# A change to a kernel

A Trainium2 kernel in Tile. Each change is traced through the code before it is run; then its result is given, and at the end why.

## The inputs

From the reference program:

~~~python
D_MODEL = 1024
BATCH = 1
SEQ = 256
DEPTH = 2
CHUNK = 64
N_MIXERS = 2
N_SSD_LAYERS = (DEPTH + 1) // 2
N_ATTN_LAYERS = DEPTH // 2
EPS = 1e-6
SSD_EXPAND = 2
SSD_D_INNER = SSD_EXPAND * D_MODEL
SSD_HEAD_DIM = 64
SSD_HEADS = SSD_D_INNER // SSD_HEAD_DIM
SSD_GROUPS = 4
SSD_HEADS_PER_GROUP = SSD_HEADS // SSD_GROUPS
SSD_STATE = 128
SSD_CONV = 4
SSD_CONV_CH = SSD_D_INNER + 2 * SSD_GROUPS * SSD_STATE
SSD_IN = SSD_D_INNER + SSD_CONV_CH + SSD_HEADS
ATTN_HEADS = 8
ATTN_HEAD_DIM = D_MODEL // ATTN_HEADS // 2
ATTN_V_DIM = 2 * ATTN_HEAD_DIM
ATTN_IN = 3 * D_MODEL
ROPE_THETA = 500000.0
ROPE_DIM = ATTN_HEAD_DIM // 4
Q_BLOCK = 128
D_FF = 2816
FFN_CONV = 3
N_A = DEPTH // 2
N_B = DEPTH - N_A
MEM_LEN = 256
MEM_HEADS = 4
MEM_HEAD_DIM = D_MODEL // 8
MEM_WIDTH = MEM_HEADS * MEM_HEAD_DIM
CONV_DIM = D_MODEL
CONV_WIDTH = 3
FOX_HEADS = 8
FOX_HEAD_DIM = D_MODEL // FOX_HEADS
FOX_WIDTH = FOX_HEADS * FOX_HEAD_DIM
D_FF_2 = ((8 * D_MODEL // 3 + 255) // 256) * 256
def setup_inputs(seed=0):
    out = dict(first_inputs(seed))
    for name, value in second_inputs(seed + 1).items():
        if name != "x":
            out[name + "_2"] = value
    return out
def setup_inputs(seed=0):
    import zlib
    import numpy as np
    out = dict(_drawn_inputs(seed))
    spreads = {}
    factors = {'ssd_conv_b': 2.775,
     'attn_q_norm_g': 2.885,
     'attn_k_norm_g': 2.957,
     'attn_lk1': 3.189,
     'attn_lk2': 5.004,
     'attn_subln_g': 3.048,
     'ffn_conv_b': 3.653,
     'ffn_norm_2': 4.304,
     'mix_norm_2': 2.909,
     'mem_norm_2': 8.0,
     'kv_norm_2': 8.0,
     'final_norm_2': 2.731}
    for name, (base, spread) in spreads.items():
        noise = np.random.default_rng([zlib.crc32(name.encode()), seed]).standard_normal(out[name].shape)
        drawn = base * np.exp(spread * noise) if base else spread * noise
        out[name] = __import__('jax').numpy.asarray(drawn.astype(out[name].dtype))
    for name, factor in factors.items():
        out[name] = (out[name] * factor).astype(out[name].dtype)
    return out
~~~

## The kernel

This version passes the check below. Parts that the changes do not touch are left out, as marked.

~~~python
import math
from contextlib import ExitStack
import numpy as np
import concourse.bass as bass
import concourse.tile as tile
from concourse import mybir
from concourse.masks import make_identity
F32 = mybir.dt.float32
F32R = mybir.dt.float32r
BF16 = mybir.dt.bfloat16
I32 = mybir.dt.int32
AF = mybir.ActivationFunctionType
ALU = mybir.AluOpType
AX = mybir.AxisListType
S = 256
D = 1024
KD = 8
KF = 22
NEG = -1e30
LINE = 64
LAMBDA_INIT = 0.8 - 0.6 * math.exp(-0.3)
INV_FREQ = (1.0, 0.1939227432012558, 0.03760603070259094, 0.007292664609849453,
# ... lines 23 to 27 left out
ROUND = 12582912.0
PI_IN = 3.1415925
COLS = (
    ("nm0", 8), ("nm1", 8), ("nf0", 8), ("nf1", 8), ("ssdn", 16),
    ("f00", 8), ("f01", 8), ("f10", 8), ("f11", 8), ("mx0", 8), ("mx1", 8),
    ("memn", 8), ("kvn", 8), ("fin", 8),
    ("cw0", 24), ("cw1", 24), ("cw2", 24), ("cw3", 24), ("cb", 24),
    ("qg2", 1), ("kg2", 1), ("dtb", 1), ("alog", 1), ("bf", 1), ("subln", 1),
    ("ac0", 8), ("ac1", 8), ("ac2", 8),
# ... lines 37 to 39 left out
COL = {}
NCOL = 0
# ... lines 42 to 44 left out
ROWS = (("dskip", 32), ("qg", 64), ("kg", 64), ("lq1", 64), ("lk1", 64), ("lq2", 64),
        ("lk2", 64), ("invf", 8))
ROW = {}
NROW = 0
# ... lines 49 to 52 left out
    def __init__(self, mv, i):
        self.mv, self.i = mv, i
    def __getitem__(self, at):
        _, k, *rest = at
        if isinstance(k, slice):
            ap = self.mv.span(k.start, k.stop)[:, :, self.i]
        else:
            ap = self.mv[k][:, self.i]
        return ap[:, rest[0]] if rest else ap
class Moving:
    def __init__(self, net, pool, n, tag, base, near):
        self.off = []
        o = 0
        for k in range(n):
            o += ((LINE if k in near else 3 * LINE) - base - o * 4) % 256 // 4
            self.off.append(o)
            o += 2 * S
        self.flat = net.t(pool, [128, o], F32R, tag)
    def __getitem__(self, k):
        o = self.off[k]
        return self.flat[:, o:o + 2 * S].rearrange("p (t s) -> p t s", t=2)
    def span(self, a, b):
        o = self.off[a]
        assert self.off[b - 1] == o + (b - 1 - a) * 2 * S
        return self.flat[:, o:o + (b - a) * 2 * S].rearrange("p (k t s) -> p k t s", t=2, s=S)
    def parts(self):
        return Part(self, 0), Part(self, 1)
class Net:
    def __init__(self, ctx, tc, I, out):
# ... lines 82 to 85 left out
        pool = lambda name, bufs, **k: ctx.enter_context(tc.tile_pool(name=name, bufs=bufs, **k))
# ... lines 87 to 130 left out
        self.rv = self.t(c, [128, NROW], F32, "rv")
        nc.sync.dma_start(out=self.rv, in_=I["rv"].to_broadcast([128, NROW]))
        self.ident = self.t(c, [128, 128], F32, "ident")
        make_identity(nc, self.ident)
# ... lines 135 to 137 left out
        for p in (0, 32):
            nc.vector.tensor_copy(out=self.sel[p:p + 32], in_=self.ident[p:p + 32, p:p + 32])
        self.ones = self.t(c, [128, 128], F32, "ones")
        nc.vector.memset(self.ones, 1.0)
        self.onesr = self.t(c, [128, 128], F32R, "onesr")
        nc.vector.tensor_copy(out=self.onesr, in_=self.ones)
    def spawn(self, gen, delay=0.0, limit=99):
        self.waiting.append((gen, delay, limit))
        self.admit()
    def admit(self):
        while self.waiting and len(self.active) < self.waiting[0][2]:
            gen, delay, _ = self.waiting.pop(0)
            self.uid += 1
            self.active.append([self.now + delay, gen, self.uid])
    def resume(self):
        self.active.sort(key=lambda a: (a[0], a[2]))
        a = self.active[0]
        d = next(a[1], None)
        if d is None:
            self.active.remove(a)
            self.admit()
        else:
            a[0] = max(self.now, a[0]) + d
    def adv(self, us):
        self.now += us
        while self.active and min(a[0] for a in self.active) <= self.now:
            self.resume()
    def drain(self):
        while self.active:
            self.now = max(self.now, min(a[0] for a in self.active))
            self.resume()
    def col(self, name, j=0, n=1, p=128):
        o = COL[name] + j
        return self.cv[0:p, o:o + n]
    def row(self, name):
        o, n = ROW[name]
        return self.rv[:, o:o + n]
    def t(self, pool, shape, dt=F32, tag=None):
        self.uid += 1
        name = f"{tag}_{self.uid}"
        n = math.prod(shape[1:])
        per = LINE // (2 if dt == BF16 else 4)
        if n % per == 0:
            return pool.tile(shape, dt, tag=tag, name=name)
        flat = pool.tile([shape[0], -(-n // per) * per], dt, tag=tag, name=name)[:, :n]
        if len(shape) == 2:
            return flat
        dims = "abcd"[:len(shape) - 1]
        return flat.rearrange(f"p ({' '.join(dims)}) -> p {' '.join(dims)}",
                              **dict(zip(dims, shape[1:])))
    def psum(self, pool, tag):
        return self.t(pool, [128, 512], F32, tag)
    def load(self, src, n):
        raw = self.t(self.wr, [128, 2048], F32, "wr")
        self.nc.sync.dma_start(out=raw[:, :n], in_=src)
        return raw
    def load_tiles(self, src, j, nt):
        raw = self.t(self.wr, [128, 2048], F32, "wr")
        self.nc.sync.dma_start(
            out=raw[:, :nt * 1024].rearrange("p (t c) -> p t c", t=nt),
            in_=src[j:j + nt].rearrange("t p c -> p t c"))
        return raw
    def split(self, raw, c0, n):
        nc = self.nc
        hi = self.t(self.wh, [128, 1024], F32R, "wh")
        lo = self.t(self.wh, [128, 1024], F32R, "wl")
        nc.scalar.activation(out=hi[:, :n], in_=raw[:, c0:c0 + n], func=AF.Copy)
        self.cnt += 1
        pool = self.share and self.cnt % self.share == 0 and (self.norm is None or self.norm.done)
        eng = nc.gpsimd if pool else nc.vector
        eng.tensor_tensor(out=lo[:, :n], in0=raw[:, c0:c0 + n],
                          in1=hi[:, :n].bitcast(F32), op=ALU.subtract)
        return hi, lo
    def mm3(self, ps, wh, wl, xh, xl, first, last):
        mm = self.nc.tensor.matmul
        mm(ps, lhsT=wh, rhs=xh, start=first, stop=False)
        mm(ps, lhsT=wh, rhs=xl, start=False, stop=False)
        mm(ps, lhsT=wl, rhs=xh, start=False, stop=last)
    def tile_T(self, ps, hi, lo, c0, nk, xh, xl, k0=0, KT=KD):
        for k in range(nk):
            c = c0 + k * 128
            self.mm3(ps, hi[:, c:c + 128], lo[:, c:c + 128], xh[:, k0 + k], xl[:, k0 + k],
                     k0 + k == 0, k0 + k == KT - 1)
            self.adv(0.325)
    def tile_out(self, ps, hi, lo, nk, yy, k0, KT, rot):
        for i in range(nk):
            k = (i + rot) % nk
            w = slice(k * 128, k * 128 + 128)
            y = yy[k0 + k]
            self.mm3(ps[:, :S], hi[:, w], lo[:, w], y[:, 0], y[:, 1], k0 + i == 0,
                     k0 + i == KT - 1)
            self.adv(0.325)
    def evac(self, fn):
        self.deferred.append(fn)
        if len(self.deferred) > self.hold and self.norm is not None:
            self.norm.force()
        if self.norm is None or self.norm.done:
            self.flush()
    def flush(self):
        if self.norm is not None:
            self.norm.force()
        fns, self.deferred = self.deferred, []
        for fn in fns:
            fn()
    def lin_T(self, src, j0, ntiles, evac, xh, xl, raw=None, late=False):
        for j in range(0, ntiles, 2):
            nt = min(2, ntiles - j)
            raw = self.load_tiles(src, j0 + j, nt) if raw is None else raw
            if late and j == 0 and nt == 2:
# ... lines 247 to 279 left out
        def ev():
            for b in range(2):
                evac(b, ps[b])
        self.evac(ev)
    def lin_out(self, src, pieces, yy, scale, after, early=0, ready=None,
                rot=0):
        KT = sum(pieces)
        ps = {}
        def part(m, i):
            if i == 0:
                ps[m] = self.psum(self.psA, "psA")
            k0, n = sum(pieces[:i]), pieces[i]
            raw = self.load(src[m][:, k0 * 128:(k0 + n) * 128], n * 128)
            cut = [n] if n <= 8 else [n - n // 2, n // 2]
            q = 0
            for c in cut:
                hi, lo = self.split(raw, q * 128, c * 128)
                self.tile_out(ps[m], hi, lo, c, yy, k0 + q, KT, rot if i else 0)
                q += c
        while ready is not None and len(ready) < pieces[0]:
            self.now = max(self.now, min(a[0] for a in self.active))
            self.resume()
        for m in range(early):
# ... lines 303 to 311 left out
    def make_norm(self, gname, split=True, sq="act", pool=None, base=64):
        return Norm(self, gname, split, sq, self.xp if pool is None else pool, base)
    def square(self, out, x, eng):
        if eng == "act":
            self.nc.scalar.activation(out=out, in_=x, func=AF.Square)
        else:
            e = self.nc.gpsimd if eng == "pool" else self.nc.vector
            e.tensor_tensor(out=out, in0=x, in1=x, op=ALU.mult)
    def rsqrt(self, v, n, pool=None):
        r = self.t(self.sm if pool is None else pool, [128, 8], F32,
                   "rs" if pool is None else "rsk")
        self.nc.gpsimd.tensor_tensor(out=r[:, :n], in0=v, in1=self.mhalf[:, :n], op=ALU.pow)
        return r
    def mulR(self, out, ps, R, nt=2, scale=None):
        parts = [(out, ps, nt)] if not isinstance(ps, list) else [
            (out[:, i:i + 1], p, 1) for i, p in enumerate(ps)]
        for o, p, n in parts:
            p = p[:, :n * S].rearrange("p (t s) -> p t s", t=n)
            if scale is None:
                self.nc.vector.tensor_tensor(out=o, in0=p, in1=self.bc(R, n), op=ALU.mult)
            else:
                self.nc.vector.scalar_tensor_tensor(out=o, in0=p, scalar=scale,
                                                    in1=self.bc(R, n), op0=ALU.mult, op1=ALU.mult)
    def bc(self, ap, n):
        return ap.unsqueeze(1).to_broadcast([128, n, ap.shape[-1]])
class Norm:
    def __init__(self, net, gname, split, sq, pool, base):
        self.n, self.g, self.split = net, gname, split
        self.done = False
        self.sq = sq
        self.keep = None
        self.wait = 5.0
        self.acc = net.t(net.s2, [128, S], F32, "nacc")
        if split:
            self.xh, self.xl = Moving(net, pool, KD, "xx", base, (0,)).parts()
    def step(self, k, x=None):
        n, nc = self.n, self.n.nc
        x = self.n.X[:, k] if x is None else x
        if self.split:
            self.scale(k, x)
        self.add(k, x)
    def add(self, k, x):
# ... lines 354 to 357 left out
        else:
            sq = n.t(n.sm, [128, S], F32, "sq")
            n.square(sq, x, self.sq if self.split or k < KD - 1 else "dve")
            if self.split or k < KD - 1:
                eng = nc.gpsimd if k < KD - 1 else nc.vector
                eng.tensor_tensor(out=self.acc, in0=self.acc, in1=sq, op=ALU.add)
            else:
# ... lines 365 to 367 left out
    def scale(self, k, x):
        n, nc = self.n, self.n.nc
        g = n.col(self.g, k)
        nc.scalar.activation(out=self.xh[:, k], in_=x, func=AF.Copy, scale=g)
        nc.vector.scalar_tensor_tensor(out=self.xl[:, k], in0=x, scalar=g,
                                       in1=self.xh[:, k].bitcast(F32),
                                       op0=ALU.mult, op1=ALU.subtract)
    def chain(self):
        n, nc = self.n, self.n.nc
        ps = n.psum(n.psM, "psM")
        for b in range(2):
            for i, p in enumerate(self.parts):
                nc.tensor.matmul(ps[:, b:b + 1], lhsT=p[:, b * 128:b * 128 + 128],
                                 rhs=n.ones[:, 0:1], start=i == 0,
                                 stop=i == len(self.parts) - 1)
        n.now += 0.85
# ... lines 384 to 387 left out
        if self.split:
# ... lines 389 to 391 left out
            nc.vector.tensor_tensor(out=rl[:, 0:2], in0=self.rN[:, 0:2],
                                    in1=rh[:, 0:2].bitcast(F32), op=ALU.subtract)
            parts = [(n.t(n.s2, [128, S], F32R, "dg"), r, n.onesr)
                     for r in (rh.bitcast(F32), rl)]
        else:
            parts = [(n.t(n.s2, [128, S], F32, "dg"), self.rN, n.ones)]
        for b in range(2):
            c = slice(b * 128, b * 128 + 128)
# ... lines 400 to 407 left out
        ps = n.psum(n.psM, "psM")
        for i, (dg, _, ones) in enumerate(parts):
            nc.tensor.matmul(ps[:, :S], lhsT=ones, rhs=dg, start=i == 0,
                             stop=i == len(parts) - 1)
        n.now += 0.22
# ... lines 413 to 419 left out
    def force(self):
        while not self.done:
            self.n.now = max(self.n.now, min(a[0] for a in self.n.active))
            self.n.resume()
def first_norm(net, gname):
    nm = net.make_norm(gname)
    for k in range(KD):
        nm.scale(k, net.X[:, k])
    def squares():
        for k in range(KD):
            nm.add(k, net.X[:, k])
            if k % 2:
                yield 1
    nm.wait = 5.5
    net.spawn(squares(), 3)
    return nm
def next_norm(net, gname, split=True, pool=None, base=64):
    box = {}
    def after(m):
        if m == 0:
            box["n"] = net.make_norm(gname, split=split, pool=pool, base=base)
        box["n"].step(m)
    return box, after
def ffn(net, nm, up, down, scale, conv, after, base=64):
    nc, tc = net.nc, net.tc
    net.norm = nm
    with ExitStack() as cx:
        gp = cx.enter_context(tc.tile_pool(name="ffg", bufs=1))
        tp = cx.enter_context(tc.tile_pool(name="fft", bufs=2))
        gg = Moving(net, gp, KF, "gg", base, (0, 11))
        gh, gl = gg.parts()
        if conv is not None:
            pads = [net.t(gp, [128, 2, S + 2], F32, f"pad{i}") for i in range(2)]
            for p in pads:
                nc.gpsimd.memset(p[:, :, 0:2], 0.0)
        held = []
        def product(j, s, t, behind):
            p = net.t(tp, [128, S], F32, "p")
            nc.gpsimd.tensor_tensor(out=p, in0=s, in1=t[:, 1], op=ALU.mult)
            with tc.issue_after(behind.ins) if behind is not None else ExitStack():
                nc.scalar.activation(out=gh[:, j], in_=p, func=AF.Copy)
            nc.gpsimd.tensor_tensor(out=gl[:, j], in0=p, in1=gh[:, j].bitcast(F32),
                                    op=ALU.subtract)
        def ev(j, nt, ps):
            j //= 2
            last = None
            if conv is None:
                t = net.t(tp, [128, 2, S], F32, "t")
                net.mulR(t, ps, nm.R)
            else:
                pd = pads[j % 2]
                net.mulR(pd[:, :, 2:], ps, nm.R)
                t = net.t(tp, [128, 2, S], F32, "t")
                for h in range(2):
                    c = j + 22 * h
                    last = nc.scalar.activation(out=t[:, h], in_=pd[:, h, 2:],
                                                func=AF.Identity,
                                                scale=net.col(f"fw{conv}2", c),
                                                bias=net.col(f"fb{conv}", c))
                    for tap in (1, 0):
                        nc.vector.scalar_tensor_tensor(
                            out=t[:, h], in0=pd[:, h, tap:tap + S],
                            scalar=net.col(f"fw{conv}{tap}", c), in1=t[:, h],
                            op0=ALU.mult, op1=ALU.add)
            s = net.t(tp, [128, S], F32, "s")
            nc.scalar.activation(out=s, in_=t[:, 0], func=AF.Silu)
            if conv is None:
                product(j, s, t, None)
                return
            for job in held:
                product(*job, last)
            held[:] = [(j, s, t)]
        net.lin_T(up, 0, 2 * KF, ev, nm.xh, nm.xl, late=True)
        net.flush()
        for job in held:
            product(*job, None)
        net.norm = None
        net.lin_out(down, (11, 11), gg, scale, after, early=0 if conv is None else 2)
class MemKV:
    def __init__(self, net, cx, layer, mkT, mvN, keep, base):
        self.net, self.layer, self.mkT, self.mvN, self.keep = net, layer, mkT, mvN, keep
        self.pool = cx.enter_context(net.tc.tile_pool(name="memp", bufs=1))
        self.base, self.got_v = base, False
    def prep(self):
        net = self.net
        self.nm = nm = net.make_norm("memn", pool=self.pool, base=self.base)
        if self.layer == 0:
            nm.keep = self.keep
            net.memn = nm
        else:
            nm.R, nm.rN, nm.done = net.memn.R, net.memn.rN, True
        def steps():
            mx = net.load(net.I["memT"].rearrange("p k s -> p (k s)"), KD * S)
            for k in range(KD):
                x = mx[:, k * S:k * S + S]
                if self.layer == 0:
                    nm.step(k, x)
                else:
                    nm.scale(k, x)
                yield 0.4
            self.ready = True
        self.ready = False
        net.spawn(steps(), 1)
    def swap(self):
        net = self.net
        net.flush()
        while not self.ready:
            net.now = max(net.now, min(a[0] for a in net.active))
            net.resume()
        net.norm, self.nm2 = self.nm, net.norm
    def back(self):
        self.net.flush()
        self.net.norm = self.nm2
    def keys(self):
        net, nm = self.net, self.nm
        def ev(j, nt, ps):
            net.mulR(self.mkT[:, j:j + nt], ps, nm.R, nt)
        self.swap()
        net.lin_T(net.I["w_mk"][self.layer], 0, 4, ev, nm.xh, nm.xl)
        self.back()
    def values(self):
        net, nm = self.net, self.nm
        def ev(b, ps):
            net.nc.scalar.activation(out=self.mvN[:, b], in_=ps, func=AF.Copy,
                                     scale=nm.rN[:, b:b + 1])
        self.swap()
        net.lin_N(net.I["w_mv"][self.layer], ev, nm.xh, nm.xl)
        self.back()
        self.got_v = True
def softplus_neg_abs(net, pool, x, out, extra=None):
    nc = net.nc
    ab, e, u, z, l = pool
    nc.vector.scalar_tensor_tensor(out=ab, in0=x, scalar=-1.0, in1=x, op0=ALU.mult, op1=ALU.max)
    if extra is None:
        nc.scalar.activation(out=e, in_=ab, func=AF.Exp, scale=-1.0)
    else:
        abx, ex, col = extra
        nc.vector.tensor_scalar(out=abx[:, S:S + 1], in0=col, scalar1=-1.0, scalar2=None,
                                op0=ALU.mult)
        nc.scalar.activation(out=ex, in_=abx, func=AF.Exp, scale=-1.0)
    nc.vector.tensor_scalar(out=u, in0=e, scalar1=1.0, scalar2=None, op0=ALU.add)
    nc.scalar.activation(out=l, in_=u, func=AF.Ln)
    yield 2
    nc.vector.tensor_scalar(out=u, in0=u, scalar1=-1.0, scalar2=None, op0=ALU.add)
    nc.vector.tensor_scalar(out=z, in0=u, scalar1=0.0, scalar2=None, op0=ALU.is_equal)
    nc.vector.tensor_tensor(out=u, in0=u, in1=z, op=ALU.add)
    nc.vector.tensor_tensor(out=l, in0=l, in1=z, op=ALU.add)
    nc.vector.tensor_tensor(out=l, in0=l, in1=e, op=ALU.mult)
    nc.vector.reciprocal(out=u, in_=u)
    nc.vector.tensor_tensor(out=out, in0=l, in1=u, op=ALU.mult)
    yield 2.0
def ssd(net, nm, after):
    nc, tc, I = net.nc, net.tc, net.I
    net.norm = nm
    net.hold = 2
    net.share = 4
    with ExitStack() as cx:
        P = lambda name, bufs: cx.enter_context(tc.tile_pool(name=name, bufs=bufs))
        yp, p1, p2, p3, p4 = (P(f"ss{i}", max(i, 1)) for i in range(5))
        yy = Moving(net, yp, 16, "yy", 192, (0, 8))
        yh, yl = yy.parts()
        pads = [net.t(yp, [128, 2, S + 3], F32, f"pad{i}") for i in range(2)]
        m3 = net.t(yp, [128, 3, 128], F32, "m3")
        ones32 = net.t(yp, [32, 128], F32, "ones32")
        rows = net.t(yp, [128, S], F32, "rows")
        NT = net.t(yp, [128, 2, 128], F32, "NT")
        cc2 = net.t(yp, [64, S], F32R, "cc2")
        got = {"dt": False}
        made = []
        def dt_chain(ps):
            sp = [net.t(p1, [128, 2, 512], F32, tag) for tag in ("xn", "xdt")]
            sp = [q[:32, b, i * S:i * S + S] for q in sp for b in range(2) for i in range(2)]
            x, l = sp[5], sp[6]
            abx = net.t(p1, [128, 512], F32, "xw")[:32, :S + 1]
            ex = net.t(p1, [128, 3, 128], F32, "cbm")[:32].rearrange("p a b -> p (a b)")[:, :S + 1]
            nc.gpsimd.memset(ones32, 1.0)
            nc.gpsimd.memset(rows[64:96, 128:256], 0.0)
            nc.vector.tensor_tensor(out=x, in0=ps[:32, :S], in1=nm.R[:32], op=ALU.mult)
            nc.vector.tensor_scalar(out=x, in0=x, scalar1=net.col("dtb", p=32), scalar2=None,
                                    op0=ALU.add)
            yield from softplus_neg_abs(net, [abx[:, :S], ex[:, :S]] + sp[2:5], x, l,
                                        (abx, ex, net.col("alog", p=32)))
            nc.vector.scalar_tensor_tensor(out=x, in0=x, scalar=0.0, in1=l,
                                           op0=ALU.max, op1=ALU.add)
            nc.vector.tensor_scalar(out=l, in0=x, scalar1=ex[:, S:S + 1], scalar2=-1.0,
                                    op0=ALU.mult, op1=ALU.mult)
            for b in range(2):
                c = slice(b * 128, b * 128 + 128)
                nc.vector.tensor_tensor_scan(out=rows[0:32, c], data0=ones32, data1=l[:, c],
                                             initial=0.0, op0=ALU.mult, op1=ALU.add)
            nc.vector.tensor_copy(out=rows[32:64], in_=x)
            nc.scalar.activation(out=rows[96:128], in_=rows[0:32], func=AF.Exp)
            dec = sp[7][:, :128]
            nc.scalar.activation(out=dec, in_=rows[0:32, 0:128], func=AF.Exp, scale=-1.0,
                                 bias=rows[0:32, 127:128])
            nc.vector.tensor_tensor(out=rows[64:96, 0:128], in0=dec, in1=x[:, 0:128], op=ALU.mult)
            nc.vector.tensor_copy(out=cc2[0:32], in_=rows[0:32])
            nc.vector.tensor_tensor(out=cc2[32:64], in0=rows[0:32], in1=cc2[0:32].bitcast(F32),
                                    op=ALU.subtract)
            nc.gpsimd.memset(m3, 1.0)
            for i in (0, 2):
                nc.gpsimd.affine_select(out=m3[:, i], in_=m3[:, i], compare_op=ALU.is_ge,
                                        fill=0.0, base=0, pattern=[[1, 128]],
                                        channel_multiplier=-1)
            yield 14
            pt = net.psum(net.psM, "psM")
            for b in range(2):
                c = slice(b * 128, b * 128 + 128)
                nc.tensor.transpose(pt[:, c], rows[:, c], net.ident)
            nc.vector.tensor_copy(out=NT.rearrange("p b c -> p (b c)"), in_=pt[:, :S])
            got["dt"] = True
        def ev_dt(j, nt, ps):
            for p in pads:
                nc.gpsimd.memset(p[:, :, 0:3], 0.0)
            net.spawn(dt_chain(ps),0)
        net.lin_T(I["w_ssd"], 0, 1, ev_dt, nm.xh, nm.xl, raw=net.first)
        v8 = lambda a: a.rearrange("p (h e) -> p h e", h=8)
        bcol = lambda a: a.unsqueeze(2).to_broadcast([128, 8, 64])
        def group(g, BT, CT, xT, y):
            while not got["dt"] or (g and g - 1 not in got):
                yield 1.0
            pc = net.psum(net.psM, "psM")
            nc.tensor.matmul(pc[:, 0:256], lhsT=BT[:, 0:128], rhs=CT, start=True, stop=True)
            nc.tensor.matmul(pc[:, 256:384], lhsT=BT[:, 128:256], rhs=CT[:, 128:256],
                             start=True, stop=True)
            cb = net.t(p1, [128, 3, 128], F32, "cbm")
            nc.vector.tensor_tensor(out=cb, in0=pc[:, :384].rearrange("p (i t) -> p i t", i=3),
                                    in1=m3, op=ALU.mult)
            xn = net.t(p1, [128, 2, 512], F32, "xn")
            for b in range(2):
                pt = net.psum(net.psM, "psM")
                for i in range(4):
                    nc.tensor.transpose(pt[:, i * 128:i * 128 + 128],
                                        xT[:, i, b * 128:b * 128 + 128], net.ident)
                nc.scalar.activation(out=xn[:, b], in_=pt, func=AF.Copy)
            net.now += 0.5
            xdt = net.t(p1, [128, 2, 512], F32, "xdt")
            xw = net.t(p1, [128, 512], F32, "xw")
            for b in range(2):
                nc.vector.tensor_tensor(out=v8(xdt[:, b]), in0=v8(xn[:, b]),
                                        in1=bcol(NT[:, b, 32 + 8 * g:40 + 8 * g]), op=ALU.mult)
            nc.gpsimd.tensor_tensor(out=v8(xw), in0=v8(xn[:, 0]),
                                    in1=bcol(NT[:, 0, 64 + 8 * g:72 + 8 * g]), op=ALU.mult)
            def seg(hp):
                pe = net.psum(net.psM, "psM")
                for u in range(2):
                    h = 8 * g + 2 * hp + u
                    sel = net.sel[:, h:h + 1].to_broadcast([64, 128])
                    nc.tensor.matmul(pe[:, u * 256:u * 256 + 256], lhsT=sel, rhs=cc2,
                                     start=True, stop=True)
                net.now += 0.22
                E = net.t(p4, [128, 2, 2, 128], F32, "E")
                for u in range(2):
                    h = 8 * g + 2 * hp + u
                    for b in range(2):
                        nc.vector.tensor_scalar(
                            out=E[:, u, b], in0=pe[:, u * 256 + b * 128:u * 256 + b * 128 + 128],
                            scalar1=NT[:, b, h:h + 1], scalar2=0.0,
                            op0=ALU.subtract, op1=ALU.min)
                Ef = E.rearrange("p u b t -> p (u b t)")
                nc.scalar.activation(out=Ef, in_=Ef, func=AF.Exp)
                nc.gpsimd.tensor_tensor(
                    out=E, in0=E,
                    in1=cb[:, 0:3:2].unsqueeze(1).to_broadcast([128, 2, 2, 128]), op=ALU.mult)
                return E
            Es = [seg(0), seg(1)]
            yield 1
            Es.append(seg(2))
            yield 1.0
            Es.append(seg(3))
            yield 4
            yp2 = [net.psum(net.psY, "psY") for _ in range(2)]
            for hp in range(4):
                E = Es[hp]
                for u in range(2):
                    c = slice((2 * hp + u) * 64, (2 * hp + u) * 64 + 64)
                    for b in range(2):
                        nc.tensor.matmul(yp2[b][:, c], lhsT=E[:, u, b], rhs=xdt[:, b, c],
                                         start=True, stop=True)
                net.now += 0.85
                if hp == 1:
                    for b in range(2):
                        nc.gpsimd.tensor_tensor(
                            out=v8(xn[:, b]), in0=v8(xn[:, b]),
                            in1=bcol(net.row("dskip")[:, 8 * g:8 * g + 8]), op=ALU.mult)
                if hp == 2:
                    po = net.psum(net.psM, "psM")
                    nc.tensor.matmul(po, lhsT=cb[:, 1], rhs=xw, start=True, stop=True)
                    net.now += 0.86
                    tmp = net.t(p1, [128, 512], F32, "xw")
                    nc.vector.tensor_tensor(out=v8(tmp), in0=v8(po),
                                            in1=bcol(NT[:, 1, 96 + 8 * g:104 + 8 * g]),
                                            op=ALU.mult)
                    nc.gpsimd.tensor_tensor(out=xn[:, 1], in0=xn[:, 1], in1=tmp, op=ALU.add)
                yield 1.6
            for b in range(2):
                nc.vector.tensor_tensor(out=y[:, b], in0=yp2[b], in1=xn[:, b], op=ALU.add)
            got[g] = True
        def gate(g, y, zs):
            while g not in got:
                yield 1.0
            ss = net.t(net.sm, [128, 8], F32, "ss")
            for b in range(2):
                nc.gpsimd.tensor_tensor(out=y[:, b], in0=y[:, b], in1=zs[:, b], op=ALU.mult)
                nc.scalar.activation(out=zs[:, b], in_=y[:, b], func=AF.Square,
                                     accum_out=ss[:, b:b + 1])
            vv = net.t(net.sm, [128, 8], F32, "nv")
            nc.vector.tensor_scalar(out=vv[:, 0:2], in0=ss[:, 0:2], scalar1=1.0 / 512,
                                    scalar2=1e-6, op0=ALU.mult, op1=ALU.add)
            rg = net.rsqrt(vv[:, 0:2], 2)
            for b in range(2):
                nc.vector.tensor_scalar(out=y[:, b], in0=y[:, b], scalar1=rg[:, b:b + 1],
                                        scalar2=None, op0=ALU.mult)
            yield 10
            for i2 in range(2):
                pt = net.psum(net.psM, "psM")
                for i in range(2):
                    for b in range(2):
                        ci = i2 * 2 + i
                        nc.tensor.transpose(pt[:, i * 256 + b * 128:i * 256 + b * 128 + 128],
                                            y[:, b, ci * 128:ci * 128 + 128], net.ident)
                for i in range(2):
                    k = 4 * g + i2 * 2 + i
                    made.append(k)
                    src = pt[:, i * 256:i * 256 + 256]
                    gcol = net.col("ssdn", k)
                    nc.scalar.activation(out=yh[:, k], in_=src, func=AF.Copy, scale=gcol)
                    nc.vector.scalar_tensor_tensor(out=yl[:, k], in0=src, scalar=gcol,
                                                   in1=yh[:, k].bitcast(F32),
                                                   op0=ALU.mult, op1=ALU.subtract)
            net.now += 0.86
        ys, zz = {}, {}
        def inner(g):
            BT = net.t(p2, [128, S], F32, "BT")
            CT = net.t(p2, [128, S], F32, "CT")
            xT = net.t(p2, [128, 4, S], F32, "xsT")
            dst = {0: (BT, CT), 2: (xT[:, 0], xT[:, 1]), 4: (xT[:, 2], xT[:, 3])}
            cc = {0: (16 + g, 20 + g), 2: (4 * g, 4 * g + 1), 4: (4 * g + 2, 4 * g + 3)}
            def ev_c(j, nt, ps):
                pd = pads[(j // 2) % 2]
                net.mulR(pd[:, :, 3:], ps, nm.R)
                y = net.t(p2, [128, 2, S], F32, "cvy")
                for h in range(2):
                    c = cc[j][h]
                    nc.scalar.activation(out=y[:, h], in_=pd[:, h, 3:], func=AF.Identity,
                                         scale=net.col("cw3", c), bias=net.col("cb", c))
                    for tap in (2, 1, 0):
                        nc.vector.scalar_tensor_tensor(
                            out=y[:, h], in0=pd[:, h, tap:tap + S],
                            scalar=net.col(f"cw{tap}", c), in1=y[:, h],
                            op0=ALU.mult, op1=ALU.add)
                    nc.scalar.activation(out=dst[j][h], in_=y[:, h], func=AF.Silu)
            net.lin_T(I["w_ssd"], 1 + 6 * g, 6, ev_c, nm.xh, nm.xl)
            net.flush()
            ys[g] = net.t(p3, [128, 2, 512], F32, "y")
            net.spawn(group(g, BT, CT, xT, ys[g]), 7.0, limit=2)
        def outer(g):
            zs = net.t(p3, [128, 2, 512], F32, "zs")
            def ev_z(b, ps):
                nc.scalar.activation(out=zs[:, b], in_=ps, func=AF.Silu, scale=nm.rN[:, b:b + 1])
            net.lin_N(I["w_z"][g], ev_z, nm.xh, nm.xl,
                      raw=[net.second, net.third] if g == 0 else None)
            net.flush()
            zz[g] = zs
        gates = 0
        for o in "z0 g0 g1 z1 g2 g3 z2 z3".split():
            (inner if o[0] == "g" else outer)(int(o[1]))
            net.hold = 1
            if gates in ys and gates in zz:
                net.spawn(gate(gates, ys[gates], zz[gates]), 0, limit=2)
                gates += 1
        net.norm = None
        net.share = 0
        net.lin_out(I["w_ssdo"], (8, 8), yy, 1.0, after, early=3, ready=made)
def attn_tables(net, cp):
    nc, I = net.nc, net.I
    pos = net.t(cp, [128, 2], I32, "pos")
    nc.gpsimd.dma_start(out=pos, in_=I["pos"])
    posf = net.t(cp, [128, 2], F32, "posf")
    nc.vector.tensor_copy(out=posf, in_=pos)
    ang = net.t(cp, [128, 2, 8], F32, "ang")
    for b in range(2):
        nc.vector.tensor_scalar(out=ang[:, b], in0=net.row("invf"), scalar1=posf[:, b:b + 1],
                                scalar2=None, op0=ALU.mult)
    nr = net.t(cp, [128, 2, 8], F32, "nr")
    nc.vector.tensor_scalar(out=nr, in0=ang, scalar1=1.0 / (2.0 * math.pi), scalar2=ROUND,
                            op0=ALU.mult, op1=ALU.add)
    nc.vector.tensor_scalar(out=nr, in0=nr, scalar1=-ROUND, scalar2=None, op0=ALU.add)
    for cst in (TWO_PI_1, TWO_PI_2, TWO_PI_3):
        nc.vector.scalar_tensor_tensor(out=ang, in0=nr, scalar=-cst, in1=ang,
                                       op0=ALU.mult, op1=ALU.add)
    nc.vector.tensor_scalar(out=ang, in0=ang, scalar1=PI_IN, scalar2=-PI_IN,
                            op0=ALU.min, op1=ALU.max)
    sn = net.t(cp, [128, 2, 8], F32, "sn")
    cs = net.t(cp, [128, 2, 8], F32, "cs")
    nc.scalar.activation(out=sn, in_=ang, func=AF.Sin)
    nc.scalar.activation(out=cs, in_=ang, func=AF.Sin, scale=0.5)
    nc.vector.scalar_tensor_tensor(out=cs, in0=cs, scalar=-2.0, in1=cs,
                                   op0=ALU.mult, op1=ALU.mult)
    nc.vector.tensor_scalar(out=cs, in0=cs, scalar1=1.0, scalar2=None, op0=ALU.add)
    rope = net.t(cp, [128, 2, 4, 2, 8], F32, "rope")
    for w, gr in enumerate(("qg", "kg")):
        g1, g2 = net.row(gr)[:, 0:8], net.row(gr)[:, 8:16]
        for i, (gg, tb) in enumerate(((g1, cs), (g2, sn), (g2, cs), (g1, sn))):
            nc.vector.tensor_tensor(out=rope[:, w, i], in0=tb, in1=net.bc(gg, 2),
                                    op=ALU.mult)
    lam = net.t(cp, [128, 2], F32, "lam")
    lt = net.t(cp, [128, 2, 64], F32, "lt")
    for i in range(2):
        nc.vector.tensor_tensor(out=lt[:, i], in0=net.row(f"lq{i + 1}"),
                                in1=net.row(f"lk{i + 1}"), op=ALU.mult)
    nc.vector.tensor_reduce(out=lam, in_=lt, axis=AX.X, op=ALU.add)
    nc.scalar.activation(out=lam, in_=lam, func=AF.Exp)
    nlam = net.t(cp, [128, 1], F32, "nlam")
    nc.vector.scalar_tensor_tensor(out=nlam, in0=lam[:, 0:1], scalar=LAMBDA_INIT,
                                   in1=lam[:, 1:2], op0=ALU.add, op1=ALU.subtract)
    nc.vector.tensor_scalar(out=nlam, in0=nlam, scalar1=-1.0, scalar2=None, op0=ALU.mult)
    sgc = net.t(cp, [128, 1], F32, "sgc")
# ... lines 838 to 844 left out
def diff_attn(net, nm, mkT, mvN, keep, tables, after):
    nc, tc, I = net.nc, net.tc, net.I
    net.norm = nm
    with ExitStack() as cx:
        P = lambda name, bufs: cx.enter_context(tc.tile_pool(name=name, bufs=bufs))
        yp, p1, p2, p3 = P("day", 1), P("da1", 1), P("da2", 2), P("da3", 3)
        yy = Moving(net, yp, 8, "yy", 64, (0, 4))
        yh, yl = yy.parts()
        rope, nlam, sgc, mk1 = tables
        got = {}
        made = []
        def qk_chain(b, ps, qT, which, key):
# ... lines 857 to 865 left out
            r = net.rsqrt(v, 8)
            nc.vector.tensor_tensor(out=t, in0=t, in1=r.unsqueeze(2).to_broadcast([128, 8, 64]),
                                    op=ALU.mult)
            ro = net.t(p2, [128, 4, 8, 8], F32, "ro")
            x1, x2 = t[:, :, 0:8], t[:, :, 8:16]
            for i, a in enumerate((x1, x2, x2, x1)):
                nc.vector.tensor_tensor(out=ro[:, i], in0=a, in1=net.bc(rope[:, which, i, b], 8),
                                        op=ALU.mult)
            nc.vector.tensor_tensor(out=x1, in0=ro[:, 0], in1=ro[:, 1], op=ALU.subtract)
            nc.vector.tensor_tensor(out=x2, in0=ro[:, 2], in1=ro[:, 3], op=ALU.add)
            yield 9
# ... lines 877 to 885 left out
        def head(half, h, qT, kT, vN):
            while got.get(half, 0) < 4:
                yield 1.2
            A = net.t(p3, [128, 2, 384], F32, "A")
# ... lines 890 to 902 left out
            for c in range(2):
# ... lines 904 to 910 left out
                for b in (1, 0):
                    n = 128 * (b + 1)
                    i = 2 * c + b
                    nc.scalar.activation(out=A[:, c, b * 128:b * 128 + n],
                                         in_=ps[:, b * 128:b * 128 + n],
                                         func=AF.Exp, scale=0.125, bias=mx[:, i:i + 1],
                                         accum_out=sums[:, i:i + 1])
            net.now += 1.55
# ... lines 919 to 935 left out
            AT = net.t(p2, [128, 384], F32, "AT")
# ... lines 937 to 970 left out
            nc.vector.scalar_tensor_tensor(out=yl[:, k], in0=pt2[:, :S], scalar=sgc,
                                           in1=yh[:, k].bitcast(F32),
                                           op0=ALU.mult, op1=ALU.subtract)
        mem = MemKV(net, cx, 0, mkT, mvN, keep, 192)
        for half in range(2):
# ... lines 976 to 985 left out
            def evv(b, ps, vN=vN, half=half):
                nc.scalar.activation(out=vN[:, b], in_=ps, func=AF.Copy, scale=nm.rN[:, b:b + 1])
                if b == 1:
                    got["v", half] = True
# ... lines 990 to 997 left out
        net.norm = None
        net.lin_out(I["w_aout"], (4, 4), yy, 1.0, after, early=1, ready=made)
def mem_attn_head(net, p2, h, qT, mkT, mvN, yh, yl, k, mem=None):
# ... lines 1001 to 1012 left out
    A = net.t(p2, [128, 2, S], F32, "mA")
    sums = net.t(net.sm, [128, 8], F32, "sums")
    for b in range(2):
        nc.scalar.activation(out=A[:, b], in_=p3[:, b], func=AF.Exp, scale=scale,
                             bias=mx[:, b:b + 1], accum_out=sums[:, b:b + 1])
    r = net.t(net.sm, [128, 8], F32, "smr")
    nc.vector.reciprocal(out=r[:, :2], in_=sums[:, :2])
# ... lines 1020 to 1029 left out
    AT = net.t(p2, [128, 2, S], F32, "mAT")
# ... lines 1031 to 1040 left out
    nc.vector.tensor_tensor(out=yl[:, k], in0=po[:, :S], in1=yh[:, k].bitcast(F32),
                            op=ALU.subtract)
def mixer_a(net, nm, mkT, mvN, after):
    nc, tc, I = net.nc, net.tc, net.I
    net.norm = nm
    with ExitStack() as cx:
        P = lambda name, bufs: cx.enter_context(tc.tile_pool(name=name, bufs=bufs))
        yp, p2 = P("may", 1), P("ma2", 2)
        yy = Moving(net, yp, 12, "yy", 64, (8,))
        yh, yl = yy.parts()
        cu = net.t(yp, [128, 8, S], F32, "cu")
        qT = net.t(yp, [128, 4, S], F32, "qmT")
        pads = [net.t(yp, [128, S + 2], F32, f"pad{i}") for i in range(2)]
        for p in pads:
            nc.gpsimd.memset(p[:, 0:2], 0.0)
        def ev_q(j, nt, ps):
            net.mulR(qT[:, j:j + 2], ps, nm.R)
            for h in (j, j + 1):
                net.spawn(mem_attn_head(net, p2, h, qT, mkT, mvN, yh, yl, 8 + h), 4, limit=2)
        def ev_cu(j, nt, ps):
            j //= 2
            t = net.t(p2, [128, 2, S], F32, "t")
            net.mulR(t, ps, nm.R)
            pd = pads[j % 2]
            nc.gpsimd.tensor_tensor(out=pd[:, 2:], in0=t[:, 0], in1=t[:, 1], op=ALU.mult)
            nc.scalar.activation(out=cu[:, j], in_=pd[:, 2:], func=AF.Copy,
                                 scale=net.col("ac2", j))
            for tap in (1, 0):
                nc.vector.scalar_tensor_tensor(out=cu[:, j], in0=pd[:, tap:tap + S],
                                               scalar=net.col(f"ac{tap}", j), in1=cu[:, j],
                                               op0=ALU.mult, op1=ALU.add)
        def ev_b(j, nt, ps):
            t = net.t(p2, [128, 2, S], F32, "t")
            net.mulR(t, ps, nm.R)
            nc.gpsimd.tensor_tensor(out=t, in0=t, in1=cu[:, j:j + 2], op=ALU.mult)
            nc.scalar.activation(out=yh[:, j:j + 2], in_=t, func=AF.Copy)
            nc.vector.tensor_tensor(out=yl[:, j:j + 2], in0=t, in1=yh[:, j:j + 2].bitcast(F32),
                                    op=ALU.subtract)
        net.lin_T(I["w_a"], 0, 4, ev_q, nm.xh, nm.xl, late=True)
        net.lin_T(I["w_a"], 4, 16, ev_cu, nm.xh, nm.xl)
        net.lin_T(I["w_a"], 20, 8, ev_b, nm.xh, nm.xl)
        net.flush()
        net.norm = None
        net.lin_out(I["w_ao"], (6, 6), yy, 1.0, after, rot=2)
def kvf(net, nm, gnext, kT, vN, c):
    nc, tc, I = net.nc, net.tc, net.I
    net.norm = nm
    with ExitStack() as cx:
        p1 = cx.enter_context(tc.tile_pool(name="kv1", bufs=1))
        nx = net.make_norm(gnext)
        def steps():
            for k in range(KD):
                nx.scale(k, net.X[:, k])
                yield 2.6
            while not nm.done:
                yield 1.0
            nx.R, nx.rN, nx.done = nm.R, nm.rN, True
        def f_chain(ps):
# ... lines 1099 to 1108 left out
            nc.vector.scalar_tensor_tensor(out=x, in0=x, scalar=0.0, in1=l,
                                           op0=ALU.min, op1=ALU.subtract)
            nc.vector.tensor_tensor_scan(out=c[:8], data0=on, data1=x, initial=0.0,
                                         op0=ALU.mult, op1=ALU.add)
        def ev_k(j, nt, ps):
            net.mulR(kT[:, j:j + 2], ps, nm.R)
# ... lines 1115 to 1118 left out
            def ev_v(b, ps, n=n):
                nc.scalar.activation(out=vN[:, b, n * 512:n * 512 + 512], in_=ps, func=AF.Copy,
                                     scale=nm.rN[:, b:b + 1])
# ... lines 1122 to 1124 left out
        net.norm = None
    return nx
def gates_both_ways(net, c, cc2, cN):
    nc = net.nc
    pt = net.psum(net.psM, "psM")
    for b in range(2):
        nc.tensor.transpose(pt[:, b * 32:b * 32 + 32], c[:, b * 128:b * 128 + 128],
                            net.ident[:32, :32])
    nc.vector.tensor_copy(out=cN, in_=pt[:, :64].rearrange("p (b h) -> p b h", b=2))
    nc.vector.tensor_scalar(out=c, in0=c, scalar1=-1.0, scalar2=None, op0=ALU.mult)
    nc.vector.tensor_copy(out=cc2[0:32], in_=c)
    nc.vector.tensor_tensor(out=cc2[32:64], in0=c, in1=cc2[0:32].bitcast(F32),
                            op=ALU.subtract)
    yield 1
def mixer_b(net, nm, mkT, mvN, kT, vN, cc2, cN, after):
    nc, tc, I = net.nc, net.tc, net.I
    net.norm = nm
    scale = 128.0 ** -0.5
    with ExitStack() as cx:
        P = lambda name, bufs: cx.enter_context(tc.tile_pool(name=name, bufs=bufs))
        yp, p2 = P("mby", 1), P("mb2", 2)
        yy = Moving(net, yp, 12, "yy", 64, (8,))
        yh, yl = yy.parts()
        qmT = net.t(yp, [128, 4, S], F32, "qmT")
        qT = net.t(yp, [128, 8, S], F32, "qT")
        made = []
        nmask = net.t(yp, [128, 128], BF16, "nmask")
        nc.gpsimd.memset(nmask, 0.0)
        nc.gpsimd.affine_select(out=nmask, in_=nmask, compare_op=ALU.is_ge, fill=NEG, base=0,
                                pattern=[[-1, 128]], channel_multiplier=1)
        def ev_q(j, nt, ps):
            net.mulR(qmT[:, j:j + 2], ps, nm.R)
            for h in (j, j + 1):
                net.spawn(mem_attn_head(net, p2, h, qmT, mkT, mvN, yh, yl, 8 + h, mem), 0.7,
                          limit=2)
        def head(h):
            ps = net.psum(net.psM, "psM")
            sel = net.sel[:, h:h + 1].to_broadcast([64, 128])
            mx = net.t(net.sm, [128, 8], F32, "mx")
            for b in (1, 0):
# ... lines 1165 to 1176 left out
            nc.vector.tensor_tensor(out=mx[:, 2:4], in0=mx[:, 0:2], in1=cq, op=ALU.add)
            nc.vector.tensor_tensor(out=mx[:, 4:6], in0=cq, in1=mx[:, 2:4], op=ALU.subtract)
            A = net.t(p2, [128, 384], F32, "fA")
            sums = net.t(net.sm, [128, 8], F32, "sums")
            for b in range(2):
                c = slice(b * 128, b * 128 + 128 * (b + 1))
                nc.scalar.activation(out=A[:, c], in_=ps[:, c], func=AF.Exp,
                                     bias=mx[:, 4 + b:5 + b], accum_out=sums[:, b:b + 1])
            net.now += 1.4
            r = net.t(net.sm, [128, 8], F32, "smr")
# ... lines 1187 to 1196 left out
            AT = net.t(p2, [128, 384], F32, "fAT")
# ... lines 1198 to 1209 left out
            nc.vector.tensor_tensor(out=yl[:, h], in0=po[:, :S], in1=yh[:, h].bitcast(F32),
                                    op=ALU.subtract)
        def ev_f(j, nt, ps):
            net.mulR(qT[:, j:j + 2], ps, nm.R, scale=scale)
            for h in (j, j + 1):
                net.spawn(head(h), 0.4, limit=2)
# ... lines 1216 to 1224 left out
        net.norm = None
        net.lin_out(I["w_bo"], (8, 4), yy, 1.0, after, early=3, ready=made)
def program(ctx, tc, I, out):
    net = Net(ctx, tc, I, out)
    nc = net.nc
    nm = first_norm(net, "nm0")
    box, after = next_norm(net, "nf0")
    ssd(net, nm, after)
    kvp = ctx.enter_context(tc.tile_pool(name="kvp", bufs=1))
# ... lines 1234 to 1236 left out
    b2, after = next_norm(net, "nm1")
    ffn(net, box["n"], I["up0"], I["dn0"], 1.0, 0, after)
    b3, after = next_norm(net, "nf1")
    diff_attn(net, b2["n"], mk, mv, kvp, tables, after)
    b4, after = next_norm(net, "f00")
    ffn(net, b3["n"], I["up1"], I["dn1"], 1.0, 1, after)
    b5, after = next_norm(net, "mx0")
    ffn(net, b4["n"], I["up2"], I["dn2"], 0.5, None, after)
    b6, after = next_norm(net, "f01")
    mixer_a(net, b5["n"], mk, mv, after)
    kvp = ctx.enter_context(tc.tile_pool(name="kvf", bufs=1))
# ... lines 1248 to 1253 left out
    kvx = cx.enter_context(tc.tile_pool(name="kvx", bufs=1))
    b7, after = next_norm(net, "kvn", pool=kvx)
# ... lines 1256 to 1259 left out
    b9, after = next_norm(net, "mx1")
    ffn(net, n8, I["up4"], I["dn4"], 0.5, None, after)
    b10, after = next_norm(net, "f11")
    mixer_b(net, b9["n"], mk, mv, kT, vN, cc2, cN, after)
    b11, after = next_norm(net, "fin", split=False)
    fo = []
    def last(m):
        if m == 0:
            fo.append(net.t(net.xp, [128, 2 * KD, S], F32, "xx"))
        after(m)
        nc.scalar.activation(out=fo[0][:, m], in_=net.X[:, m], func=AF.Copy,
                             scale=net.col("fin", m))
# ... lines 1272 to 1275 left out
    for k in (0, 2, 1, 3, 4, 6, 5, 7):
        if k in (2, 6):
            nc.gpsimd.tensor_tensor(out=fo[:, k], in0=fo[:, k], in1=fn.R, op=ALU.mult)
        else:
            nc.vector.tensor_tensor(out=fo[:, k], in0=fn.ps[:, :S], in1=fo[:, k], op=ALU.mult)
    for k in (0, 2, 4, 6):
        nc.sync.dma_start(out=out[:, k:k + 2], in_=fo[:, k:k + 2])
def pack(inp):
# ... lines 1284 to 1286 left out
    def actT(x):
        return cc(x[0].T.reshape(KD, 128, S).transpose(1, 0, 2))
    def tiles(w):
        K, N = w.shape
        n = -(-N // 128)
        if n * 128 != N:
            w = np.concatenate([w, np.zeros((K, n * 128 - N), w.dtype)], axis=1)
        return w.reshape(K // 128, 128, n, 128).transpose(2, 1, 0, 3).reshape(n, 128, K)
    def nat(w):
        N = w.shape[1] // 512
        return cc(w.reshape(2, 4, 128, N, 512).transpose(3, 0, 2, 1, 4).reshape(N, 2, 128, 2048))
    d = {"xT": actT(a["x"]), "memT": actT(a["mem_2"]),
         "pos": cc(a["positions"][0].reshape(2, 128).T)}
    vec = {
# ... lines 1301 to 1304 left out
        "mx0": a["mix_norm_2"][0], "mx1": a["mix_norm_2"][1], "memn": a["mem_norm_2"],
        "kvn": a["kv_norm_2"], "fin": a["final_norm_2"], "cb": a["ssd_conv_b"][0],
        "dtb": a["ssd_dt_bias"][0], "alog": a["ssd_a_log"][0], "bf": a["b_f_2"],
        "subln": a["attn_subln_g"][0],
# ... lines 1309 to 1317 left out
    for n, key in (("qg2", "attn_q_norm_g"), ("kg2", "attn_k_norm_g")):
        half = np.concatenate([np.ones(16, f), a[key][0][16:]])
        vec[n] = np.concatenate([half, half])
    cv = np.zeros((128, NCOL), f)
# ... lines 1322 to 1362 left out
def kernel(**inputs):
# ... lines 1364 to 1367 left out
    I = {k: nc.dram_tensor(k, v.shape, mybir.dt.from_np(v.dtype), kind="ExternalInput").ap()
         for k, v in arrays.items()}
    out = nc.dram_tensor("outT", (128, KD, S), F32, kind="ExternalOutput").ap()
# ... lines 1371 to 1376 left out
~~~

## The check

Each version is built for the chip and then run in the instruction-level simulator with its race detector on. The run must end, and the outputs must be finite and agree with the reference within bounds. A version can fail by a data race, a semaphore race, a deadlock, NaN or inf, wrong values, a read of memory that it has not written, or a refusal by the build. The simulator fills memory that was never written with NaN and refuses most reads of bytes that still belong to an earlier tile. Tile gives a tile its slot at its first write; tiles of one tag take their slots in the order in which the code first writes them, while other ready work may be reordered; a deadlock over slots is found when the kernel is built.

## Change 1, to the kernel above

~~~diff
--- before.py
+++ after.py
@@ -580,9 +580,10 @@
         yh, yl = yy.parts()
         pads = [net.t(yp, [128, 2, S + 3], F32, f"pad{i}") for i in range(2)]
         m3 = net.t(yp, [128, 3, 128], F32, "m3")
-        ones32 = net.t(yp, [32, 128], F32, "ones32")
+        ones32 = net.ones[:32]
         rows = net.t(yp, [128, S], F32, "rows")
         NT = net.t(yp, [128, 2, 128], F32, "NT")
+        nNT = net.t(yp, [128, 2, 32], F32, "nNT")
         cc2 = net.t(yp, [64, S], F32R, "cc2")
         got = {"dt": False}
         made = []
@@ -592,7 +593,6 @@
             x, l = sp[5], sp[6]
             abx = net.t(p1, [128, 512], F32, "xw")[:32, :S + 1]
             ex = net.t(p1, [128, 3, 128], F32, "cbm")[:32].rearrange("p a b -> p (a b)")[:, :S + 1]
-            nc.gpsimd.memset(ones32, 1.0)
             nc.gpsimd.memset(rows[64:96, 128:256], 0.0)
             nc.vector.tensor_tensor(out=x, in0=ps[:32, :S], in1=nm.R[:32], op=ALU.mult)
             nc.vector.tensor_scalar(out=x, in0=x, scalar1=net.col("dtb", p=32), scalar2=None,
@@ -627,6 +627,8 @@
                 c = slice(b * 128, b * 128 + 128)
                 nc.tensor.transpose(pt[:, c], rows[:, c], net.ident)
             nc.vector.tensor_copy(out=NT.rearrange("p b c -> p (b c)"), in_=pt[:, :S])
+            nc.vector.tensor_scalar(out=nNT, in0=NT[:, :, 0:32], scalar1=-1.0, scalar2=None,
+                                    op0=ALU.mult)
             got["dt"] = True
         def ev_dt(j, nt, ps):
             for p in pads:
@@ -669,15 +671,15 @@
                                      start=True, stop=True)
                 net.now += 0.22
                 E = net.t(p4, [128, 2, 2, 128], F32, "E")
+                h0 = 8 * g + 2 * hp
+                nc.vector.tensor_tensor(
+                    out=E, in0=pe.rearrange("p (u b t) -> p u b t", u=2, b=2),
+                    in1=NT[:, :, h0:h0 + 2].rearrange("p b u -> p u b").unsqueeze(3)
+                    .to_broadcast([128, 2, 2, 128]), op=ALU.min)
                 for u in range(2):
-                    h = 8 * g + 2 * hp + u
                     for b in range(2):
-                        nc.vector.tensor_scalar(
-                            out=E[:, u, b], in0=pe[:, u * 256 + b * 128:u * 256 + b * 128 + 128],
-                            scalar1=NT[:, b, h:h + 1], scalar2=0.0,
-                            op0=ALU.subtract, op1=ALU.min)
-                Ef = E.rearrange("p u b t -> p (u b t)")
-                nc.scalar.activation(out=Ef, in_=Ef, func=AF.Exp)
+                        nc.scalar.activation(out=E[:, u, b], in_=E[:, u, b], func=AF.Exp,
+                                             bias=nNT[:, b, h0 + u:h0 + u + 1])
                 nc.gpsimd.tensor_tensor(
                     out=E, in0=E,
                     in1=cb[:, 0:3:2].unsqueeze(1).to_broadcast([128, 2, 2, 128]), op=ALU.mult)
~~~

### Trace

1. The hunks in order.
- Hunk 1a: `ones32` becomes `net.ones[:32]`, a view of the resident constant, and its 32x128 tile in `yp` goes away.
- Hunk 1b: a new tile `nNT`, [128, 2, 32] F32, in `yp`, tag `nNT`.
- Hunk 2: `nc.gpsimd.memset(ones32, 1.0)` is removed from `dt_chain`.
- Hunk 3: after the copy into `NT`, a Vector op writes `nNT = -NT[:, :, 0:32]`.
- Hunk 4, in `seg`: four Vector `tensor_scalar` ops (subtract, min 0) become one `tensor_tensor` min of the PSUM tile `pe` with a broadcast of `NT`. One Exp over 512 columns becomes four Exps over 128 columns, each with a bias column of `nNT`. The mask multiply on GpSimd stays.

2. Who writes the ones before the scan reads them? `self.ones = self.t(c, [128, 128], F32, "ones")` is followed by `nc.vector.memset(self.ones, 1.0)`, in the setup that ends before `spawn`. The only printed use of `ones32` is `tensor_tensor_scan(out=rows[0:32, c], data0=ones32, data1=l[:, c], ...)`. The shapes are [32,128] for data0, [32,128] for data1 and [32,128] for the output, for b=0 and b=1 alike. The printed uses of `net.ones` afterwards are reads, such as `rhs=n.ones[:, 0:1]` in `chain`. So the values are 1.0, as they were after the removed memset.

3. Operand rules for the scan: `ones` starts at partition 0. `l` is `sp[6]`, a view of `xdt` cut with `q[:32, ...]`, so it too starts at partition 0. Both SBUF inputs therefore begin in one quadrant, and the Trainium skill's VectorE hang needs inputs from different quadrants. The removed memset carried one wait, the scan on GpSimd. With the tile gone, no remaining reader needs it. The memset of `rows[64:96, 128:256]` stays.

4. Space in `yp`: `ones32` held 128*4 = 512 bytes per partition, while `nNT` needs 64*4 = 256. For `net.t`, n = 64 and per = 16, so 64 % 16 == 0 and the plain tile path is taken. The pool does not grow. `yp` is `ss0` with `max(0,1)` = 1 slot, and `nNT` is made once, so no second tile waits for its slot.

5. Contents of `nNT`: transposing `rows[:, c]` puts rows partition q at column q of `pt`, so `NT[s, b, q]` holds row q at position 128b+s. Columns 0..31 are the running sums of `l`. Input [128, 2, 32] and output [128, 2, 32] agree. The op is Vector, SBUF to SBUF, F32. All 32 heads are covered: the last read is g=3, hp=3, h0=30, u=1, column 31:32, in range.

6. Is `nNT` traced before any group reads it? The write stands before `got["dt"] = True` with no `yield` between them, and `group` spins on `while not got["dt"]`. The tile dependencies then give the Exp a wait on the Vector write, and the Vector write one on the copy into `NT`. Nothing rewrites `NT` or `nNT` later in `ssd`.

7. Shapes of the min. `pe` is [128, 512], and `"p (u b t) -> p u b t"` with u=2, b=2 gives t=128. Element (u,b,t) sits at column u*256+b*128+t, exactly the old slice. `NT[:, :, h0:h0+2]` is [128, b=2, u=2]. After the permute it is [128, u, b] with steps 1 and 128, and `unsqueeze(3)` makes [128,2,2,1], broadcast to [128,2,2,128] with step 0 on t. Trip g=0, hp=0, u=1, b=0 reads `NT[:,0,1]`; g=1, hp=2, u=0, b=1 reads `NT[:,1,12]`; g=3, hp=3, u=1, b=1 reads `NT[:,1,31]`. Each equals the old `NT[:, b, h]`. A missing permute would have swapped b and u silently, since both are 2; the `"p b u -> p u b"` string prevents that.

8. Is that operand encodable? It has three free dimensions that do not merge: (1,2), (128,2), (0,128). The Trainium skill's DVE operand page describes the tensor_tensor layout as three 3-D patterns, and its SBUF page has the partition carried by dim 0, here one whole row per step. The GpSimd multiply on E already has a three-dimensional free pattern of steps 0, 256 and 1. A step-0 innermost dimension occurs in `bcol`. Only `pe` is in PSUM, so the limit of one PSUM tensor input on VectorE is kept, and the output is F32 in SBUF. The PSUM tile accepts `.rearrange`, as `v8(po)` does.

9. Does the arithmetic hold? Old: exp(min(pe - NT, 0)). New: exp(min(pe, NT) - NT), the difference coming from the activation's `scale * in + bias` with scale 1 and bias -NT. If pe < NT, this is exp(pe - NT); otherwise it is exp(0) = 1 exactly. The subtraction is still one F32 rounding of the same two numbers. `l` is x*exp(alog)*(-1), at most 0, so the sums fall and t >= s gives pe <= NT up to rounding; for t < s the clamp gives 1, multiplied by the mask's 0. No exponent argument is positive, so there is no overflow.

10. The bias index: `nNT[:, b, h0 + u:h0 + u + 1]` is [128,1] F32, and `out=E[:, u, b]` is [128,128]. Over u, b in {0,1}, the four Exps cover all 512 columns of E once. Could an Exp see E before the min is finished? It crosses from Vector to ScalarE on the same tile, so the tile dependency yields a semaphore wait. The GpSimd multiply then depends on all four Exps through E.

11. PSUM and slots: `pe` has two matmuls into disjoint columns [0,256) and [256,512), each `start=True, stop=True`, and neither accumulates later. The single reader now waits for both; the bank's two engines are serialised within the tensor. The psM slot is released after that one read. E is first written by the min, in the same trace position as the former first subtract, in `p4` with 4 slots: Es[0..3] fill four, and the next group is held by `g - 1 not in got`. The order of first writes is unchanged, so no new slot cycle arises.

12. Leftover names: `h` inside the matmul loop is still defined for `sel`; the removed inner `h` is replaced by `h0 + u`. `Ef` has no later use. The hidden parts of `__init__`, `lin_T` and the others contain nothing that the new lines depend on beyond `ones`, whose creation is printed.

13. Weighing: no fault was found. The riskiest new access is the permuted broadcast of `NT` against PSUM `pe`; `.rearrange("p b u -> p u b")` closes its indexing, and the three-dimensional operand layout closes its legality. The forecast is that the build accepts this version and the values agree with the reference.

Verdict before the run: it passes the check (chance of passing: 94 in 100).

### Result

The version passed the check. It also gave the right result on a Trainium2 chip.

## Why change 1 passed

A near version produced NaN or inf:

~~~text
NonfiniteError: dt.float32@psM_123_757_set:[[512, 128], [1, 128]]_acted has 3125 nonfinite elements, 19.073486328125%
~~~

From that version to this one:

~~~diff
--- before.py
+++ after.py
@@ -581,7 +581,8 @@
         pads = [net.t(yp, [128, 2, S + 3], F32, f"pad{i}") for i in range(2)]
         m3 = net.t(yp, [128, 3, 128], F32, "m3")
-        ones32 = net.t(yp, [32, 128], F32, "ones32")
+        ones32 = net.ones[:32]
         rows = net.t(yp, [128, S], F32, "rows")
         NT = net.t(yp, [128, 2, 128], F32, "NT")
+        nNT = net.t(yp, [128, 2, 32], F32, "nNT")
         cc2 = net.t(yp, [64, S], F32R, "cc2")
         got = {"dt": False}
@@ -593,5 +594,4 @@
             abx = net.t(p1, [128, 512], F32, "xw")[:32, :S + 1]
             ex = net.t(p1, [128, 3, 128], F32, "cbm")[:32].rearrange("p a b -> p (a b)")[:, :S + 1]
-            nc.gpsimd.memset(ones32, 1.0)
             nc.gpsimd.memset(rows[64:96, 128:256], 0.0)
             nc.vector.tensor_tensor(out=x, in0=ps[:32, :S], in1=nm.R[:32], op=ALU.mult)
@@ -628,6 +628,6 @@
                 nc.tensor.transpose(pt[:, c], rows[:, c], net.ident)
             nc.vector.tensor_copy(out=NT.rearrange("p b c -> p (b c)"), in_=pt[:, :S])
-            nc.vector.tensor_scalar(out=NT[:, :, 0:32], in0=NT[:, :, 0:32], scalar1=-1.0,
-                                    scalar2=None, op0=ALU.mult)
+            nc.vector.tensor_scalar(out=nNT, in0=NT[:, :, 0:32], scalar1=-1.0, scalar2=None,
+                                    op0=ALU.mult)
             got["dt"] = True
         def ev_dt(j, nt, ps):
@@ -672,14 +672,16 @@
                 net.now += 0.22
                 E = net.t(p4, [128, 2, 2, 128], F32, "E")
+                h0 = 8 * g + 2 * hp
+                nc.vector.tensor_tensor(
+                    out=E, in0=pe.rearrange("p (u b t) -> p u b t", u=2, b=2),
+                    in1=NT[:, :, h0:h0 + 2].rearrange("p b u -> p u b").unsqueeze(3)
+                    .to_broadcast([128, 2, 2, 128]), op=ALU.min)
                 for u in range(2):
-                    h = 8 * g + 2 * hp + u
                     for b in range(2):
-                        nc.scalar.activation(
-                            out=E[:, u, b], in_=pe[:, u * 256 + b * 128:u * 256 + b * 128 + 128],
-                            func=AF.Exp, bias=NT[:, b, h:h + 1])
-                for u in range(2):
-                    nc.vector.scalar_tensor_tensor(
-                        out=E[:, u], in0=E[:, u], scalar=1.0, in1=cb[:, 0:3:2],
-                        op0=ALU.min, op1=ALU.mult)
+                        nc.scalar.activation(out=E[:, u, b], in_=E[:, u, b], func=AF.Exp,
+                                             bias=nNT[:, b, h0 + u:h0 + u + 1])
+                nc.gpsimd.tensor_tensor(
+                    out=E, in0=E,
+                    in1=cb[:, 0:3:2].unsqueeze(1).to_broadcast([128, 2, 2, 128]), op=ALU.mult)
                 return E
             Es = [seg(0), seg(1)]
~~~

The easiest place to break is the exponential of the decay. For t < s, `pe` exceeds `NT[s]`, because the running sums only fall, so `pe - NT` is positive and can be large. The later multiply by `cb` does not save such an element, since inf times a mask zero is NaN. The line that keeps it right is the Vector op with `op=ALU.min` against the broadcast `NT`, placed before `func=AF.Exp`. With `bias=nNT[...]` the exponent is min(pe, NT) - NT, never above 0.

The near version ran `nc.scalar.activation(... in_=pe[...], func=AF.Exp, bias=NT[:, b, h:h + 1])` straight on PSUM and clamped afterwards with `scalar=1.0 ... op0=ALU.min`. Its message names a psM tile read as 128 partitions by 128 columns, with 3125 of 16384 results nonfinite (19.07 %). That size matches one `[128, 128]` Exp, taken before the clamp. The rule, that a nonfinite result of an Exp on the way fails, comes from the check and the message. That version had negated `NT` in place. Here `nNT` is separate, so the min can still read the sums with their own sign (they are at most 0).

The trace in hindsight. Step 9 decided it: the clamp precedes Exp, and "No exponent argument is positive" holds for both t < s and t >= s. Steps 5 and 7 recount correctly: the last head is 8*3 + 2*3 + 1 = 31, and the steps 1, 128 and 0 are right. In step 4, 512 bytes leave and 256 enter. Step 12's statement that the hidden parts "contain nothing that the new lines depend on beyond `ones`" is a guess about left-out lines, which the pass supports. Step 8 rested legality partly on a page's layout name; the build's acceptance and the chip run settle that operand.

To carry over. When a clamp on an exponent difference is split or moved around an activation, check that the clamp still acts before Exp for the masked positions too, since a later min or mask comes after the overflow. Check also that the clamp's operand still holds the sign it needs.
